# A change to a kernel

A Trainium2 kernel in raw Bass. Each change is traced through the code before it is run; then its result is given, and at the end why.

## The inputs

From the reference program:

~~~python
D_MODEL = 1024
BATCH = 1
SEQ = 256
DEPTH = 2
N_HEADS = 8
N_KV_HEADS = 2
HEAD_DIM = 64
ATTN_WIDTH = N_HEADS * HEAD_DIM
KV_WIDTH = N_KV_HEADS * HEAD_DIM
WINDOW = 128
BLOCK = 128
ROPE_DIM = HEAD_DIM // 4
ROPE_THETA = 500000.0
CONV_WIDTH = D_MODEL - ATTN_WIDTH
CONV_K = 3
MIX_WIDTH = ATTN_WIDTH + CONV_WIDTH
IN_WIDTH = ATTN_WIDTH + 2 * KV_WIDTH + 3 * CONV_WIDTH
SPLITS = (ATTN_WIDTH, ATTN_WIDTH + KV_WIDTH, ATTN_WIDTH + 2 * KV_WIDTH,
          ATTN_WIDTH + 2 * KV_WIDTH + CONV_WIDTH, ATTN_WIDTH + 2 * KV_WIDTH + 2 * CONV_WIDTH)
N_EXPERT_GROUPS = 4
EXPERTS_PER_GROUP = 8
N_EXPERTS = N_EXPERT_GROUPS * EXPERTS_PER_GROUP
TOP_K = 2
D_EXPERT = 512
MOE_BLOCK = 256
EPS = 1e-6
NEG_INF = -1e30
HEAD_DIM_2 = 128
ATTN_WIDTH_2 = N_HEADS * HEAD_DIM_2
IDX_HEADS = 16
IDX_DIM = 64
TOPK_MAX = 256
Q_BLOCK = 128
D_RNN = 1408
RNN_BLOCKS = 16
RNN_BLOCK_DIM = D_RNN // RNN_BLOCKS
CONV_WIDTH_2 = 4
LRU_C = 8.0
ROPE_THETA_2 = 10000.0
NORM_EPS = 1e-6
def setup_inputs(seed=0):
    out = dict(first_inputs(seed))
    for name, value in second_inputs(seed + 1).items():
        if name != "x":
            out[name + "_2"] = value
    return out
def setup_inputs(seed=0):
    import zlib
    import numpy as np
    out = dict(_drawn_inputs(seed))
    spreads = {}
    factors = {'attn_sink': 8.0,
     'norm_conv_out': 3.192,
     'b_router_group': 6.436,
     'b_router_expert': 4.127,
     'norm_g_2': 2.76,
     'conv_b_2': 3.291,
     'b_rg_2': 8.0,
     'b_ig_2': 8.0,
     'final_g_2': 2.78}
    for name, (base, spread) in spreads.items():
        noise = np.random.default_rng([zlib.crc32(name.encode()), seed]).standard_normal(out[name].shape)
        drawn = base * np.exp(spread * noise) if base else spread * noise
        out[name] = __import__('jax').numpy.asarray(drawn.astype(out[name].dtype))
    for name, factor in factors.items():
        out[name] = (out[name] * factor).astype(out[name].dtype)
    return out
~~~

## The kernel

This version passes the check below. Parts that the changes do not touch are left out, as marked.

~~~python
from contextlib import ExitStack
import numpy as np
import concourse.bass as bass
from concourse import mybir
F32 = mybir.dt.float32
I32 = mybir.dt.int32
ALU = mybir.AluOpType
ACT = mybir.ActivationFunctionType
AX = mybir.AxisListType
P = 128
SEQ = 256
NT = SEQ // P
D = 1024
KD = D // P
DEPTH = 2
EPS = 1e-6
NEG = -1e30
TAKEN = -3e38
HEADS = 8
HD1 = 64
KVH = 2
QW = HEADS * HD1
KVW = KVH * HD1
CW = D - QW
IN1 = QW + 2 * KVW + 3 * CW
ROT1 = 8
GROUPS = 4
PER_GROUP = 8
NE = GROUPS * PER_GROUP
DE = 512
FE = DE // P
SLOTS = 64
ROUNDS = SEQ // SLOTS
ROUTER_W = GROUPS + NE
HD2 = 128
AW2 = HEADS * HD2
IH = 16
ID = 64
TOPK = min(256, SEQ // 4)
RNN = 1408
RT = RNN // P
RB = 16
RBD = RNN // RB
LRU_C = 8.0
TAPS2 = 4
Q2, K2, V2, GA2, IQ2 = 0, 1024, 2048, 3072, 4096
IK2 = IQ2 + IH * ID
XR2 = IK2 + ID + IH
GR2 = XR2 + RNN
MA2 = GR2 + RNN
MB2 = MA2 + D
IN2 = MB2 + D
BETWEEN = 2 * DEPTH
SECOND = BETWEEN + 1
FINAL = SECOND + DEPTH
RING = 6
EXTRA = 2
SLOT_F = 4096
BANKS = 8
MOE_BANKS = 4
BLOCK_PAIRS = [(j, i) for j in range(RT) for i in range(RT)
               if i * P < -(-(j + 1) * P // RBD) * RBD and (i + 1) * P > (j * P // RBD) * RBD]
NBP = len(BLOCK_PAIRS)
COLS = {}
_at = 0
for _name, _n in [("g_attn", 4), ("g_conv", 4), ("conv1", 12), ("conv2", TAPS2 * RT), ("conv2_b", RT),
                  ("b_rg", RT), ("b_ig", RT), ("lam", RT)]:
    COLS[_name] = (_at, _n)
    _at += _n
NCOLS = _at
NROPE1 = NT * (HEADS + KVH) * ROT1
INV2 = HD2 // 2 + ID // 2
TWO_PI_PARTS = (6.28125, 0.0019340515136718750, 1.2556659146999e-6)
ROUNDER = 12582912.0
BESIDE_HEAD = [[("u", 1), ("gc", 2)], [("u", 2)], [("gc", 3)], [("u", 3), ("gb", 0)], [("gb", 1), ("gb", 2)], [("gb", 3)],
               [("out1", 0)], [("out1", 1)]]
OUT1 = [(0, 0, 1), (0, 1, 1), (0, 0, 0), (0, 1, 0), (1, 0, 1), (1, 0, 0), (1, 1, 1), (1, 1, 0)]
def psum_tiles():
    names = []
    for layer in range(DEPTH):
        names += [("hT", 2 * layer, j) for j in range(4)]
        names += [("q", layer, t) for t in range(NT)] + [("kv", layer, t) for t in range(NT)]
        names += [("gc", layer, j) for j in range(2)]
# ... lines 84 to 91 left out
        names += [("out1", layer, i) for i in range(2, 8)]
        names += [("hT", 2 * layer + 1, j) for j in range(4)]
        names += [("logits", layer, 0), ("rank", layer, 0), ("gather", layer, 0), ("gather", layer, 1)]
    for layer in range(DEPTH):
        names += [("hT", SECOND + layer, j) for j in range(4)]
        names += [("xr", layer, j) for j in range(6)]
        for c in range(15):
# ... lines 99 to 115 left out
TILE = psum_tiles()
assert len(TILE) == max(TILE.values()) + 1
class Steps:
    def __init__(self, eng, own, base=None):
        self.eng, self.own, self.base, self.n, self.last = eng, own, base or {}, {}, None
    def value(self, sem):
        n = self.n.get(sem.name, 0)
        return self.base[sem.name] + n if sem.name in self.base else n
    def __call__(self, ins, sem=None):
        sem = sem or self.own
        ins.then_inc(sem, 1)
        self.n[sem.name] = self.n.get(sem.name, 0) + 1
        self.last = (sem, self.value(sem))
    def marks(self, ins, sem, value):
        ins.then_inc(sem, 1)
        self.last = (sem, value)
    def settle(self):
        if self.last is not None:
            self.eng.wait_ge(*self.last)
def program(nc, x_in, cols_in, rows_in, rope1_in, gains_in, router_in, w_in, w_out, w_gate, w_up, w_down,
            positions, w_in2, w_lru, w_oa, w_or, w_o, out, upto=99):
    with ExitStack() as ctx:
        def sem(name):
            return ctx.enter_context(nc.semaphore(name))
        ring = ctx.enter_context(nc.sbuf_tensor("ring", [P, RING, SLOT_F], F32))
        x = ctx.enter_context(nc.sbuf_tensor("x", [P, NT, D], F32))
        h = ctx.enter_context(nc.sbuf_tensor("h", [P, NT, D], F32))
        hT = ctx.enter_context(nc.sbuf_tensor("hT", [P, KD, SEQ], F32))
        ident = ctx.enter_context(nc.sbuf_tensor("ident", [P, P], F32))
        ones = ctx.enter_context(nc.sbuf_tensor("ones", [P, P], F32))
        zeros = ctx.enter_context(nc.sbuf_tensor("zeros", [P, P], F32))
        before = ctx.enter_context(nc.sbuf_tensor("before", [P, P], F32))
        iota_i = ctx.enter_context(nc.sbuf_tensor("iota_i", [P, SLOTS], I32))
        iota_f = ctx.enter_context(nc.sbuf_tensor("iota_f", [P, SLOTS], F32))
        cols = ctx.enter_context(nc.sbuf_tensor("cols", [P, DEPTH, NCOLS], F32))
        rows = ctx.enter_context(nc.sbuf_tensor("rows", [P, DEPTH * (ROUTER_W + HEADS) + INV2], F32))
        gain = ctx.enter_context(nc.sbuf_tensor("gain", [P, D], F32))
        ang = ctx.enter_context(nc.sbuf_tensor("ang", [P, NT, INV2], F32))
        cos2 = ctx.enter_context(nc.sbuf_tensor("cos2", [P, NT, INV2], F32))
        sin2 = ctx.enter_context(nc.sbuf_tensor("sin2", [P, NT, INV2], F32))
        pos_i = ctx.enter_context(nc.sbuf_tensor("pos_i", [P, NT], I32))
        pos_f = ctx.enter_context(nc.sbuf_tensor("pos_f", [P, NT], F32))
        decay = ctx.enter_context(nc.sbuf_tensor("decay", [P, DEPTH, RT], F32))
        lam_t = ctx.enter_context(nc.sbuf_tensor("lam_t", [P, 4, DEPTH, RT], F32))
        power = ctx.enter_context(nc.sbuf_tensor("power", [P, 4], F32))
        stat = ctx.enter_context(nc.sbuf_tensor("stat", [P, 64], F32))
        small = ctx.enter_context(nc.sbuf_tensor("small", [P, 15, NT, NE], F32))
        causal = ctx.enter_context(nc.sbuf_tensor("causal", [P, 3 * P], F32))
        top8 = ctx.enter_context(nc.sbuf_tensor("top8", [P, 16], F32))
        trips_i = ctx.enter_context(nc.sbuf_tensor("trips_i", [P, 2], I32))
        WORK = 18240
        work = ctx.enter_context(nc.sbuf_tensor("work", [P, WORK], F32))
        top = {}
        def carve(phase, *shape):
            n = int(np.prod(shape))
            at = top.get(phase, 0)
            top[phase] = at + n
            assert top[phase] <= WORK, (phase, top[phase])
            v = work[:, at:at + n]
            if len(shape) == 2:
                v = v.rearrange("p (a b) -> p a b", a=shape[0])
            if len(shape) == 3:
                v = v.rearrange("p (a b c) -> p a b c", a=shape[0], b=shape[1])
            return v
# ... lines 180 to 209 left out
        def gathered(b, half):
            return xg[:, b * KD + half * KD // 2:b * KD + (half + 1) * KD // 2].rearrange("p a b -> p (a b)")
# ... lines 212 to 236 left out
        banks = [ctx.enter_context(nc.psum_tensor(f"bank{b}", [P, 512], F32)) for b in range(BANKS)]
# ... lines 238 to 246 left out
        own_dve = sem("dve_steps")
# ... lines 248 to 269 left out
        SEGS = ["mix0", "moe0", "mix1", "moe1", "b2"]
        w_loaded = {s: [sem(f"w_loaded_{s}_{k}") for k in range(RING + EXTRA)] for s in SEGS}
        moe = [{n: sem(f"moe{l}_{n}") for n in ["picked", "wpicked", "full4", "full5", "full6", "full7", "read4", "read5",
                                                "read6", "read7", "silu", "scattered", "dve", "act", "x_ready"]}
               for l in range(DEPTH)]
# ... lines 275 to 289 left out
        def bank(name):
            return banks[TILE[name] % BANKS]
        def uses(name):
            return TILE[name] // BANKS + 1
        def full(eng, name):
            eng.wait_ge(psum_full[TILE[name] % BANKS], uses(name))
        def emptied(eng, name):
            eng.wait_ge(psum_read[TILE[name] % BANKS], uses(name))
        def col(layer, name, k, rows_=slice(0, P)):
            a, n = COLS[name]
            return cols[rows_, layer, a + k:a + k + 1]
        SINK0 = DEPTH * ROUTER_W
        INV0 = SINK0 + DEPTH * HEADS
        def mixer_piece(j):
            return (j + RING - 1) % RING
        def mixer_count(j):
            return 32 if j == RING else 16
        MIX_PIECES = [("in", 0, QW), ("in", QW, 2 * KVW), ("in", QW + 2 * KVW + CW, CW),
                      ("in", QW + 2 * KVW + 2 * CW, CW), ("in", QW + 2 * KVW, CW), ("out", 0, 512), ("out", 512, 512)]
        MIX_LAST = [("q", 1), ("kv", 1), ("gc", 3), ("u", 3), ("gb", 3), ("out1", 3), ("out1", 7)]
# ... lines 310 to 325 left out
        PXR, PROPE, PV, PLRU, PGR, PGA, PMB, PMA, PO = 0, 3, 10, 12, 14, 17, 19, 25, 29
        def piece(slot, k, n):
            words = ring[:, slot, 0:k * n] if slot < RING else extra[:, slot - RING, 0:k * n]
            return words.rearrange("p (k n) -> p k n", k=k)
        T_COMB, T_GU, T_NEXT, T_HID, T_OUT, PAIR_TILES = 0, 1, 3, 5, 6, 8
        MOE_TILES = 4 * PAIR_TILES
        PER_BANK = MOE_TILES // MOE_BANKS
        PER_PAIR = 6
        TURN = 4 * PER_PAIR
        MOE_RING = RING + EXTRA
        ROUND_TRIPS = TURN // MOE_RING
        assert TURN % MOE_RING == 0
        def piece_last(n):
            pair, idx = n // PER_PAIR, n % PER_PAIR
            return PAIR_TILES * pair + (T_GU, T_GU, T_GU + 1, T_GU + 1, T_OUT + 1, T_OUT + 1)[idx]
        block = ctx.enter_context(nc.Block())
        @block.sync
        def _(sp):
# ... lines 344 to 347 left out
            def left_by_experts(layer, slot):
                m = piece_last(TURN - MOE_RING + slot)
                sp.wait_ge(moe[layer][f"full{4 + m % 4}"], last_turn * PER_BANK + (m // 4 + 1))
            def mixer(layer):
                for j, (kind, c0, n) in enumerate(MIX_PIECES):
                    slot = mixer_piece(j)
                    if j == RING:
                        full(sp, ("q", layer, 1))
                    elif layer > 0:
                        left_by_experts(layer - 1, slot)
                    src = (w_in if kind == "in" else w_out)[layer].rearrange("(k p) n -> p k n", p=P)
                    sp.dma_start(piece(slot, KD, n), src[:, :, c0:c0 + n]).then_inc(w_loaded[f"mix{layer}"][slot], 16)
            def expert_piece(layer, e0, n):
                p, idx, slot = n // PER_PAIR, n % PER_PAIR, n % MOE_RING
                e = e0 + (2 * p + (idx % 2 if idx >= 4 else idx // 2))
                if idx >= 4:
                    src = w_down[layer].rearrange("e (k p) n -> e p k n", p=P)
                    dst = piece(slot, FE, D)
                else:
                    src = (w_gate if idx % 2 == 0 else w_up)[layer].rearrange("e (k p) n -> e p k n", p=P)
                    dst = piece(slot, KD, DE)
                sp.dma_start(dst, src[e]).then_inc(w_loaded[f"moe{layer}"][slot], 16)
            def experts(layer):
                for n in range(TURN):
# ... lines 372 to 376 left out
                    else:
                        m = piece_last(n - MOE_RING)
                        sp.wait_ge(moe[layer][f"full{4 + m % 4}"], m // 4 + 1)
                    expert_piece(layer, 0, n)
                sp.wait_ge(trips_ready, layer + 1)
                last = sp.value_load(trips_i[0:1, 1:2], min_val=GROUPS - 1, max_val=GROUPS * ROUNDS - 1)
                with sp.Fori(0, last) as i:
                    g = ((i + 1) % GROUPS) * PER_GROUP
                    for n in range(TURN):
                        m = piece_last((n - MOE_RING) % TURN)
                        sp.wait_ge(moe[layer][f"full{4 + m % 4}"],
                                   i * PER_BANK + (m // 4 + 1 + (PER_BANK if n >= MOE_RING else 0)))
                        expert_piece(layer, g, n)
# ... lines 390 to 418 left out
        def _(pool):
            S = Steps(pool, own_pool)
# ... lines 421 to 441 left out
            def inverse_root(src, dst, n):
                pool.tensor_tensor(dst, src, power[:, 0:n], ALU.pow).then_inc(rstd_ready, 1)
            def inverse_rms(stage):
                for t in range(NT):
                    pool.wait_ge(mean_ready, NT * stage + t + 1)
                    inverse_root(stat[:, 2 + t:3 + t], stat[:, 4 + t:5 + t], 1)
# ... lines 448 to 474 left out
        def _(act):
            S = Steps(act, own_act)
            def load_gain(stage):
                if stage > 0:
                    act.wait_ge(h_ready, 2 * stage)
                act.dma_start(gain[:], gains_in[stage]).then_inc(gain_loaded, 16)
            def square(stage, t):
                S(act.activation(h[:, t], x[:, t], ACT.Square, accum_out=stat[:, t:t + 1]), sumsq_ready)
            def even_hT(stage):
                for j in (0, 2):
                    full(act, ("hT", stage, j))
                    act.copy(hT[:, 2 * j:2 * j + 2].rearrange("p a b -> p (a b)"), bank(("hT", stage, j))[:]
                             ).then_inc(psum_read[TILE[("hT", stage, j)] % BANKS], 1)
            def empty(name, dst, src, func=ACT.Copy, **kw):
                full(act, name)
                act.activation(dst, src, func, **kw).then_inc(psum_read[TILE[name] % BANKS], 1)
            load_gain(0)
            act.dma_start(cos1, rope1_in[:, 0]).then_inc(rope1_loaded, 16)
# ... lines 493 to 496 left out
            def second_block_tables():
                act.wait_ge(consts_loaded, 48)
                act.wait_ge(lam_in, 1)
                act.activation(lam_t[:, 1], lam_t[:, 0], ACT.Exp, scale=-1.0).then_inc(lam_exp, 1)
                act.wait_ge(angles_ready, 1)
                S(act.activation(sin2[:], sin2[:], ACT.Sin))
                S(act.activation(cos2[:], cos2[:], ACT.Sin), tables2_ready)
            for layer in range(DEPTH):
                if layer > 0:
                    for t in range(NT):
                        act.wait_ge(moe[layer - 1]["x_ready"], t + 1)
                        square(2 * layer, t)
                even_hT(2 * layer)
# ... lines 510 to 516 left out
                def gate_tile(nm, j):
                    if nm in ("gc", "gb"):
                        empty((nm, layer, j), (gc if nm == "gc" else gb)[:, j], bank((nm, layer, j))[:, 0:SEQ])
# ... lines 520 to 525 left out
                def exponentials(hh):
                    act.wait_ge(negmax, layer * HEADS + hh + 1)
                    st = stat[:, 16 + 8 * (hh % 2):24 + 8 * (hh % 2)]
                    for qb in range(NT):
                        S(act.activation(s1[:, hh % 2, qb], s1[:, hh % 2, qb], ACT.Exp, bias=st[:, 2 + qb:3 + qb],
                                         accum_out=st[:, 4 + qb:5 + qb]))
                    S(act.activation(st[:, 6:8], st[:, 2:4], ACT.Exp,
                                     bias=rows[:, SINK0 + layer * HEADS + hh:SINK0 + layer * HEADS + hh + 1]), exps)
                def convolved(f):
                    act.wait_ge(conv_out, 4 * layer + f + 1)
                    S(act.activation(sq[:, 4 + f], yc[:, f], ACT.Square))
                    S(act.activation(yT[:, 4 + f], yc[:, f], ACT.Copy, scale=col(layer, "g_conv", f)), conv_sq)
# ... lines 538 to 565 left out
                if layer == DEPTH - 1:
                    full(act, ("rank", layer, 0))
                    act.dma_start(gain_second, gains_in[SECOND]).then_inc(gain_second_loaded, 16)
                empty(("gather", layer, 0), gathered(0, 0), bank(("gather", layer, 0))[:])
                act.wait_ge(trips_ready, layer + 1)
                n = act.value_load(trips_i[0:1, 0:1], min_val=GROUPS, max_val=GROUPS * ROUNDS)
                M = moe[layer]
                with act.Fori(0, n) as i:
                    def m_full(m):
                        act.wait_ge(M[f"full{4 + m % 4}"], i * PER_BANK + (m // 4 + 1))
                    def m_bank(m):
                        return banks[4 + m % 4]
# ... lines 578 to 594 left out
            for t in range(NT):
                act.wait_ge(moe[DEPTH - 1]["x_ready"], t + 1)
                square(BETWEEN, t)
            for layer in range(DEPTH):
# ... lines 599 to 652 left out
                def exponentials2(hh):
                    act.wait_ge(negmax2, layer * HEADS + hh + 1)
                    st = stat[:, 16 + 8 * (hh % 2):24 + 8 * (hh % 2)]
                    b = hh % 2
                    S(act.activation(s2[:, b, 0:P], s2[:, b, 0:P], ACT.Exp, bias=st[:, 2:3], accum_out=st[:, 4:5]))
                    S(act.activation(s2[:, b, P:], s2[:, b, P:], ACT.Exp, bias=st[:, 3:4], accum_out=st[:, 5:6]), exps2)
                act.wait_ge(hidden_ready, layer + 1)
                def gate(hh):
                    empty(("ga", layer, hh), ga_all[:, hh], bank(("ga", layer, hh))[:, 0:SEQ])
# ... lines 662 to 683 left out
        def _(dve):
            S = Steps(dve, own_dve)
            def normalise(stage, t, dst=h):
# ... lines 687 to 693 left out
                else:
                    dve.wait_ge(gain_loaded, 16 * (stage + (stage < SECOND)))
                S(dve.scalar_tensor_tensor(out=dst[:, t], in0=x[:, t], scalar=stat[:, 4 + t:5 + t],
                                           in1=gain_second if stage == SECOND else gain[:],
                                           op0=ALU.mult, op1=ALU.mult), h_ready)
            def odd_hT(stage):
                for j in (1, 3):
                    name = ("hT", stage, j)
                    full(dve, name)
                    dve.tensor_copy(hT[:, 2 * j:2 * j + 2].rearrange("p a b -> p (a b)"), bank(name)[:]
                                    ).then_inc(psum_read[TILE[name] % BANKS], 1)
            for t in range(NT):
                dve.wait_ge(x_loaded[t], 16)
# ... lines 707 to 783 left out
                def gated_input(j):
                    name = ("u", layer, j)
                    emptied(dve, ("gc", layer, j))
                    full(dve, name)
                    S.settle()
                    S.marks(dve.tensor_tensor(cu[:, j, 1:SEQ + 1], bank(name)[:, 0:SEQ], gc[:, j], ALU.mult),
                            psum_read[TILE[name] % BANKS], uses(name))
# ... lines 791 to 804 left out
                def weights(hh):
                    st = stat[:, 16 + 8 * (hh % 2):24 + 8 * (hh % 2)]
                    dve.wait_ge(exps, layer * HEADS + hh + 1)
                    S(dve.tensor_tensor(st[:, 4:6], st[:, 4:6], st[:, 6:8], ALU.add))
                    S.settle()
                    S(dve.reciprocal(st[:, 4:6], st[:, 4:6]))
                    S.settle()
                    for qb in range(NT):
                        S(dve.tensor_scalar(s1[:, hh % 2, qb], s1[:, hh % 2, qb], st[:, 4 + qb:5 + qb], None, ALU.mult),
                          probs if qb == NT - 1 else None)
# ... lines 815 to 841 left out
            def pick_first(dst, src, mx, idx, wide, far):
                n = src.shape[-1]
                S(dve.tensor_tensor(dst, src, mx.unsqueeze(2).to_broadcast([P, NT, n]), ALU.is_equal))
                S.settle()
                S(dve.scalar_tensor_tensor(out=wide, in0=dst, scalar=-far, in1=idx, op0=ALU.mult, op1=ALU.add))
                S.settle()
                S(dve.tensor_reduce(stat[:, 42:44], wide, AX.X, ALU.min))
                S.settle()
                S(dve.tensor_tensor(dst, wide, stat[:, 42:44].unsqueeze(2).to_broadcast([P, NT, n]), ALU.is_equal))
                S.settle()
# ... lines 852 to 918 left out
            def turns(layer):
                S.settle()
                for r in range(1, ROUNDS):
                    S(dve.tensor_scalar(stat[:, 50 + r:51 + r], stat[:, 50:51], float(SLOTS * r), float(GROUPS),
                                        ALU.is_gt, ALU.mult))
                S.settle()
                S(dve.tensor_reduce(stat[:, 54:55], stat[:, 51:50 + ROUNDS], AX.X, ALU.add))
                S.settle()
                S(dve.tensor_scalar(trips_i[:, 1:2], stat[:, 54:55], float(GROUPS - 1), None, ALU.add))
                S(dve.tensor_scalar(trips_i[:, 0:1], stat[:, 54:55], float(GROUPS), None, ALU.add), trips_ready)
                S.settle()
            def experts(layer):
                M = moe[layer]
                def picks(T, g):
                    slots = small[:, 14, :, bass.ds(g, PER_GROUP)]
                    for t in range(NT):
                        T(dve.tensor_tensor(pick[:, t], iota_f[:].unsqueeze(1).to_broadcast([P, PER_GROUP, SLOTS]),
                                            slots[:, t].unsqueeze(2).to_broadcast([P, PER_GROUP, SLOTS]), ALU.is_equal))
                    T.settle()
                    T(dve.tensor_scalar(slots, slots, -float(SLOTS), None, ALU.add), M["picked"])
                def weighted_picks(T, g):
                    gates = small[:, 12, :, bass.ds(g, PER_GROUP)]
                    T.settle()
                    for t in range(NT):
                        T(dve.tensor_tensor(wpick[:, t], pick[:, t],
                                            gates[:, t].unsqueeze(2).to_broadcast([P, PER_GROUP, SLOTS]), ALU.mult),
                          M["wpicked"] if t == NT - 1 else None)
                    T.settle()
# ... lines 947 to 950 left out
                full(dve, name)
                dve.tensor_copy(gathered(0, 1), bank(name)[:]).then_inc(psum_read[TILE[name] % BANKS], 1)
                n = dve.value_load(trips_i[0:1, 0:1], min_val=GROUPS, max_val=GROUPS * ROUNDS)
                STEPS = 3
                with dve.Fori(0, n) as i:
                    T = Steps(dve, M["dve"], {M["dve"].name: i * STEPS, M["picked"].name: i + 1,
                                              M["wpicked"].name: i + 1})
                    next_group = ((i + 1) % GROUPS) * PER_GROUP
                    def m_full(m):
                        dve.wait_ge(M[f"full{4 + m % 4}"], i * PER_BANK + (m // 4 + 1))
                    def m_bank(m):
                        return banks[4 + m % 4]
# ... lines 963 to 989 left out
                        S(dve.tensor_tensor(xs, banks[2 * t + hf][:], xs, ALU.add), M["x_ready"] if hf else None)
                for t in range(NT):
                    normalise(2 * layer + 2, t, h if layer + 1 < DEPTH else x)
            def second(layer):
# ... lines 994 to 1098 left out
                def logits(hh):
# ... lines 1100 to 1105 left out
                    S.marks(dve.scalar_tensor_tensor(out=s2[:, b], in0=bank(name)[:, 0:3 * P], scalar=HD2 ** -0.5,
                                                     in1=bias2, op0=ALU.mult, op1=ALU.add),
                            psum_read[TILE[name] % BANKS], uses(name))
                    S.settle()
                    S(dve.tensor_reduce(st[:, 0:1], s2[:, b, 0:P], AX.X, ALU.max))
# ... lines 1111 to 1113 left out
                def weights(hh):
                    st = stat[:, 16 + 8 * (hh % 2):24 + 8 * (hh % 2)]
                    b = hh % 2
                    dve.wait_ge(exps2, layer * HEADS + hh + 1)
                    S(dve.reciprocal(st[:, 4:6], st[:, 4:6]))
                    S.settle()
                    S(dve.tensor_scalar(s2[:, b, 0:P], s2[:, b, 0:P], st[:, 4:5], None, ALU.mult))
                    S(dve.tensor_scalar(s2[:, b, P:], s2[:, b, P:], st[:, 5:6], None, ALU.mult), probs2)
                def attended(hh):
                    name = ("Y2", layer, hh)
                    full(dve, name)
                    S.marks(dve.tensor_copy(qT[:, hh], bank(name)[:, 0:SEQ]), psum_read[TILE[name] % BANKS], uses(name))
                logits(0)
                weights(0)
# ... lines 1128 to 1138 left out
                for j in range(8):
                    name = ("mb", layer, j)
                    dve.wait_ge(sig_ready, layer * 16 + j + 1)
                    S.marks(dve.tensor_tensor(merged[:, j], sig[j % 2], bank(name)[:, SEQ:], ALU.mult),
                            psum_read[TILE[name] % BANKS], uses(name))
                for j in range(8):
                    name = ("ma", layer, j)
                    dve.wait_ge(sig_ready, layer * 16 + 8 + j + 1)
                    S.settle()
                    S.marks(dve.tensor_tensor(pT2[:, 0, 0:SEQ], sig[j % 2], bank(name)[:, SEQ:], ALU.mult),
                            psum_read[TILE[name] % BANKS], uses(name))
                    S.settle()
                    S(dve.tensor_tensor(merged[:, j], merged[:, j], pT2[:, 0, 0:SEQ], ALU.add), merged_ready)
                for i in range(4):
# ... lines 1153 to 1155 left out
                    xs = x[:, t, pc * 512:(pc + 1) * 512]
                    S.marks(dve.tensor_tensor(xs, bank(name)[:], xs, ALU.add), psum_read[TILE[name] % BANKS], uses(name))
                    if pc == 1:
                        S.settle()
# ... lines 1160 to 1162 left out
                odd_hT(2 * layer + 1)
                router(layer)
                experts(layer)
            S(dve.tensor_scalar(causal[:, 0:P], before[:], NEG, None, ALU.mult))
            S(dve.memset(causal[:, P:2 * P], 0.0))
            S(dve.tensor_scalar(causal[:, 2 * P:], before[:], NEG, None, ALU.mult))
            S.settle()
            for t in range(NT):
                normalise(SECOND, t)
            for layer in range(DEPTH):
                second(layer)
        @block.tensor
        def _(pe):
            def claim(name):
                if TILE[name] >= BANKS:
                    pe.wait_ge(psum_read[TILE[name] % BANKS], uses(name) - 1)
            def done(mm, name):
                mm.then_inc(psum_full[TILE[name] % BANKS], 1)
            def turn_h(stage):
                for t in range(NT):
                    pe.wait_ge(h_ready, NT * stage + t + 1)
                    for j in range(4):
                        name = ("hT", stage, j)
                        if t == 0:
                            claim(name)
                        for k in range(2):
                            f = 2 * j + k
                            mm = pe.transpose(bank(name)[:, k * SEQ + t * P:k * SEQ + (t + 1) * P],
                                              h[:, t, f * P:(f + 1) * P], ident[:])
                        if t == NT - 1:
                            done(mm, name)
                for j in range(4):
                    emptied(pe, ("hT", stage, j))
            def by_token(name, w, n, t):
                claim(name)
                for k in range(KD):
                    mm = pe.matmul(bank(name)[:, 0:n], hT[:, k, t * P:(t + 1) * P], w[:, k, 0:n],
                                   start=(k == 0), stop=(k == KD - 1))
                done(mm, name)
            def by_feature(dst, w, f, rhs=None, nk=KD):
                rhs = hT if rhs is None else rhs
                for k in range(nk):
                    mm = pe.matmul(dst, w[:, k, f * P:(f + 1) * P], rhs[:, k], start=(k == 0), stop=(k == nk - 1))
                return mm
            def gather(dst, half, pair):
                for kk in range(KD // 2):
                    k = half * KD // 2 + kk
                    for t in range(NT):
                        mm = pe.matmul(dst[:, kk * P:(kk + 1) * P], h[:, t, k * P:(k + 1) * P],
                                       pick[:, t, 2 * pair:2 * pair + 2].rearrange("p a b -> p (a b)"),
                                       start=(t == 0), stop=(t == NT - 1))
                return mm
            pe.wait_ge(masks_ready, 1)
            for layer in range(DEPTH):
                seg = f"mix{layer}"
                def arrive(j):
                    pe.wait_ge(w_loaded[seg][mixer_piece(j)], mixer_count(j))
                    return piece(mixer_piece(j), KD, MIX_PIECES[j][2])
                turn_h(2 * layer)
                w = arrive(0)
                for t in range(NT):
                    by_token(("q", layer, t), w, 512, t)
                w = arrive(1)
                for t in range(NT):
                    by_token(("kv", layer, t), w, 2 * KVW, t)
                def gate_tile(nm, j):
                    w_ = arrive({"gc": 2, "u": 3, "gb": 4}[nm])
                    name = (nm, layer, j)
                    claim(name)
                    done(by_feature(bank(name)[:, 0:SEQ], w_, j), name)
                gate_tile("gc", 0)
                gate_tile("gc", 1)
                pe.wait_ge(roped1, layer + 1)
                for j in range(3):
                    name = ("qkT", layer, j)
                    claim(name)
                    for k in range(2):
                        for t in range(NT):
# ... lines 1241 to 1246 left out
                def scores(hh):
                    name = ("S1", layer, hh)
                    claim(name)
                    r = slice(64 * (hh % 2), 64 * (hh % 2) + 64)
                    kk = kT1[r, 0 if hh % 2 == hh // 4 else 1]
                    for qb in range(NT):
                        mm = pe.matmul(bank(name)[:, qb * SEQ:(qb + 1) * SEQ], qT1[r, hh // 2, qb * P:(qb + 1) * P], kk,
                                       start=True, stop=True)
                    done(mm, name)
                def mixer_out(i):
                    hf, t, part = OUT1[i]
                    name = ("out1", layer, i)
                    w_ = arrive(5 + hf)
                    claim(name)
                    for j in range(4):
                        mm = pe.matmul(bank(name)[:], yT[:, 4 * part + j, t * P:(t + 1) * P], w_[:, 4 * part + j],
                                       start=(j == 0), stop=(j == 3))
                    done(mm, name)
                scores(0)
                gate_tile("u", 0)
                for hh in range(HEADS):
                    if hh + 1 < HEADS:
                        scores(hh + 1)
                    name = ("PT1", layer, hh)
                    claim(name)
                    pe.wait_ge(probs, layer * HEADS + hh + 1)
                    for kb in range(NT):
# ... lines 1274 to 1285 left out
                    if hh % 2 == 0:
                        claim(yn)
                    r = slice(64 * (hh % 2), 64 * (hh % 2) + 64)
                    v0 = QW + KVW + (hh // 4) * HD1
                    for kb in range(NT):
                        mm = pe.matmul(bank(yn)[r, 0:SEQ], qkv[:, kb, v0:v0 + HD1], pT1[:, hh % 2, kb],
                                       start=(kb == 0), stop=(kb == NT - 1))
                    if hh % 2 == 1:
                        done(mm, yn)
                for j in range(4):
                    emptied(pe, ("Y1", layer, j))
                name = ("ss", layer, 0)
                claim(name)
                for part in range(2):
                    for t in range(NT):
                        o = (2 * part + t) * P
                        for j in range(4):
                            mm = pe.matmul(bank(name)[:, o:o + P], sq[:, 4 * part + j, t * P:(t + 1) * P], ones[:],
                                           start=(j == 0), stop=(j == 3))
                done(mm, name)
                for i in range(2, 8):
                    mixer_out(i)
                turn_h(2 * layer + 1)
                pe.wait_ge(router_loaded, 16 * (layer + 1))
                name = ("logits", layer, 0)
                claim(name)
                for t in range(NT):
                    for k in range(KD):
                        mm = pe.matmul(bank(name)[:, t * P:(t + 1) * P], hT[:, k, t * P:(t + 1) * P], w_router[:, k],
                                       start=(k == 0), stop=(k == KD - 1))
                done(mm, name)
                pe.wait_ge(assign_ready, layer + 1)
                name = ("rank", layer, 0)
                claim(name)
                A = small[:, 10]
                pe.matmul(bank(name)[:, 0:NE], before[:], A[:, 0], start=True, stop=True)
                pe.matmul(bank(name)[:, NE:2 * NE], before[:], A[:, 1], start=True, stop=False)
                pe.matmul(bank(name)[:, NE:2 * NE], ones[:], A[:, 0], start=False, stop=True)
                pe.matmul(bank(name)[:, 2 * NE:3 * NE], ones[:], A[:, 0], start=True, stop=False)
                mm = pe.matmul(bank(name)[:, 2 * NE:3 * NE], ones[:], A[:, 1], start=False, stop=True)
                done(mm, name)
                pe.wait_ge(moe[layer]["picked"], 1)
                for half in range(2):
                    name = ("gather", layer, half)
                    claim(name)
                    done(gather(bank(name), half, 0), name)
                M = moe[layer]
                seg = f"moe{layer}"
                last_static = TILE[("gather", layer, 1)]
                for b in range(BANKS):
                    n_b = last_static // BANKS + (1 if b <= last_static % BANKS else 0)
                    pe.wait_ge(psum_read[b], n_b)
                for b in range(4):
                    pe.matmul(banks[b][:], zeros[:], x[:, 0, 0:512], start=True, stop=True, skip_group_check=True)
                pe.wait_ge(trips_ready, layer + 1)
                n = pe.value_load(trips_i[0:1, 0:1], min_val=GROUPS, max_val=GROUPS * ROUNDS)
                with pe.Fori(0, n) as i:
                    def m_claim(m):
                        if m >= MOE_BANKS:
                            pe.wait_ge(M[f"read{4 + m % 4}"], i * PER_BANK + m // 4)
                    def m_emptied(m):
                        pe.wait_ge(M[f"read{4 + m % 4}"], i * PER_BANK + (m // 4 + 1))
                    def m_bank(m):
                        return banks[4 + m % 4]
                    def m_done(mm, m):
                        mm.then_inc(M[f"full{4 + m % 4}"], 1)
                    def weights_in(p, idx):
                        n = PER_PAIR * p + idx
                        pe.wait_ge(w_loaded[seg][n % MOE_RING], (i * ROUND_TRIPS + (n // MOE_RING + 1)) * 16)
                        return piece(n % MOE_RING, *((KD, DE) if idx < 4 else (FE, D)))
                    def scatter(p):
                        b = p % 2
                        for m in (T_COMB, T_OUT, T_OUT + 1):
                            m_emptied(PAIR_TILES * p + m)
                        for t in range(NT):
                            for hf in range(2):
                                mm = pe.matmul(banks[2 * t + hf][:], comb[:, b, t * P:(t + 1) * P],
                                               ysb[:, b, hf * 512:(hf + 1) * 512], start=False, stop=True,
                                               skip_group_check=True)
                        return mm
                    for p in range(4):
# ... lines 1367 to 1378 left out
                        for side in range(2):
# ... lines 1380 to 1383 left out
                            for k in range(KD):
                                lhs = xg[:, b * KD + k, side * SLOTS:(side + 1) * SLOTS]
                                pe.matmul(m_bank(m)[gate, :], lhs, wg[:, k], start=(k == 0), stop=(k == KD - 1),
                                          skip_group_check=True)
                                mu = pe.matmul(m_bank(m)[up, :], lhs, wu[:, k], start=(k == 0), stop=(k == KD - 1),
                                               skip_group_check=True)
                            m_done(mu, m)
                        if p > 0:
# ... lines 1392 to 1394 left out
                        for half in range(2):
                            m = m0 + T_NEXT + half
                            m_claim(m)
                            m_done(gather(m_bank(m), half, (p + 1) % 4), m)
                        m = m0 + T_HID
                        m_claim(m)
# ... lines 1401 to 1404 left out
                        m_done(mm, m)
                        m_claim(m0 + T_OUT)
                        m_claim(m0 + T_OUT + 1)
                        wd = [weights_in(p, 4), weights_in(p, 5)]
                        m_emptied(m)
                        for f in range(FE):
                            for hf in range(2):
                                for side in range(2):
                                    r = slice(64 * side, 64 * side + 64)
                                    mm = pe.matmul(m_bank(m0 + T_OUT + hf)[r, :],
                                                   hidT[:, b, f * P + 64 * side:f * P + 64 * side + 64],
                                                   wd[side][:, f, hf * 512:(hf + 1) * 512],
                                                   start=(f == 0), stop=(f == FE - 1), skip_group_check=True)
                                    if f == FE - 1 and side == 1:
                                        m_done(mm, m0 + T_OUT + hf)
                    scatter(3).then_inc(M["scattered"], 1)
                    for half in range(2):
                        m_emptied(PAIR_TILES * 3 + T_NEXT + half)
            pe.wait_ge(moe[DEPTH - 1]["x_ready"], NT)
            for layer in range(DEPTH):
                def arrive2(j):
                    at = layer * NB2 + j
                    kind, _, n = B2_PIECES[j]
                    pe.wait_ge(w_loaded["b2"][at % RING], 16 * (at // RING + 1))
                    if kind == "lru":
                        return ring[:, at % RING, 0:n].rearrange("p (b n) -> p b n", n=P)
                    return piece(at % RING, RT if kind == "or" else KD, n)
                turn_h(SECOND + layer)
                def rnn_inputs(nm, p0):
                    for j in range(6):
                        if j % 2 == 0:
                            w_ = arrive2(p0 + j // 2)
                        name = (nm, layer, j)
                        claim(name)
                        for f in range(min(2, RT - 2 * j)):
                            mm = by_feature(bank(name)[:, f * SEQ:(f + 1) * SEQ], w_, 2 * (j % 2) + f)
                        done(mm, name)
                rnn_inputs("xr", PXR)
                def turn_rope(c):
                    name = ("ropeT", layer, c)
                    claim(name)
                    pe.wait_ge(roped2, 14 * layer + c + 1)
                    for k in range(4 if c < 12 else 1):
                        mm = pe.transpose(bank(name)[:, k * P:(k + 1) * P], roped[:, c % 4, k * P:(k + 1) * P], ident[:])
                    done(mm, name)
                for c in range(15):
# ... lines 1451 to 1465 left out
                for j in range(0, 12, 2):
                    names = [("dots", layer, j), ("dots", layer, j + 1)]
                    for n_ in names:
                        claim(n_)
                    cnt, w_ = (4, P) if j < 4 else (2, SEQ)
                    for k in range(cnt):
                        for odd in range(2):
# ... lines 1473 to 1477 left out
                            mm = pe.matmul(bank(names[odd])[:, k * w_:(k + 1) * w_], iqT[r, hd // 2, qb * P:(qb + 1) * P],
                                           ikT[r, 0:w_], start=True, stop=True)
                            if k == cnt - 1:
                                done(mm, names[odd])
                wr, wi = arrive2(PLRU), arrive2(PLRU + 1)
                pe.wait_ge(conv2_done, layer + 1)
                for j in range(RT):
                    name = ("gates", layer, j)
                    claim(name)
                    mine = [(n, i) for n, (jj, i) in enumerate(BLOCK_PAIRS) if jj == j]
                    for g, wg_ in enumerate((wr, wi)):
# ... lines 1489 to 1493 left out
                def scores2(hh):
                    name = ("S2", layer, hh)
                    claim(name)
                    pe.matmul(bank(name)[:, 0:P], qT[:, hh, 0:P], kT[:, hh, 0:P], start=True, stop=True)
                    mm = pe.matmul(bank(name)[:, P:3 * P], qT[:, hh, P:], kT[:, hh], start=True, stop=True)
                    done(mm, name)
                for c in range(8):
# ... lines 1501 to 1503 left out
                def gate(hh):
                    name = ("ga", layer, hh)
                    w_ = arrive2(PGA + hh // 4)
                    claim(name)
                    done(by_feature(bank(name)[:, 0:SEQ], w_, hh % 4), name)
                scores2(0)
                gate(0)
                for hh in range(HEADS):
                    if hh + 1 < HEADS:
                        scores2(hh + 1)
                    name = ("PT2", layer, hh)
                    claim(name)
                    pe.wait_ge(probs2, layer * HEADS + hh + 1)
                    b = hh % 2
# ... lines 1518 to 1558 left out
def _columns(v):
    return v.reshape(-1, P).T
def _block_diagonal(w):
    whole = np.zeros((RNN, RNN), w.dtype)
    for b in range(RB):
        whole[b * RBD:(b + 1) * RBD, b * RBD:(b + 1) * RBD] = w[b]
    return np.concatenate([whole[i * P:(i + 1) * P, j * P:(j + 1) * P] for j, i in BLOCK_PAIRS], axis=1)
def kernel(**inputs):
# ... lines 1567 to 1574 left out
    def inverse_frequencies(theta, dim):
        return (f(theta) ** (-np.arange(0, dim, 2, dtype=f) / f(dim))).astype(f)
# ... lines 1577 to 1597 left out
    args = {k: nc.dram_tensor(f"{k}_dram", v.shape, mybir.dt.from_np(v.dtype), kind="ExternalInput").ap()
            for k, v in arrays.items()}
    out = nc.dram_tensor("out_dram", (SEQ, D), F32, kind="ExternalOutput").ap()
# ... lines 1601 to 1604 left out
~~~

## The check

Each version is built for the chip and then run in the instruction-level simulator with its race detector on. The run must end, and the outputs must be finite and agree with the reference within bounds. A version can fail by a data race, a semaphore race, a deadlock, NaN or inf, wrong values, a read of memory that it has not written, or a refusal by the build. The simulator fills memory that was never written with NaN and refuses most reads of bytes that still belong to an earlier tile.

## Change 1, to the kernel above

~~~diff
--- before.py
+++ after.py
@@ -57,6 +57,7 @@
 EXTRA = 2
 SLOT_F = 4096
 BANKS = 8
+IDLE_START, IDLE_EXPERTS, IDLE_MIXER, IDLE_BETWEEN, IDLE_ROUTER, IDLE_PICKS = 16, 18, 12, 36, 22, 9
 MOE_BANKS = 4
 BLOCK_PAIRS = [(j, i) for j in range(RT) for i in range(RT)
                if i * P < -(-(j + 1) * P // RBD) * RBD and (i + 1) * P > (j * P // RBD) * RBD]
@@ -1178,7 +1179,12 @@
                     pe.wait_ge(psum_read[TILE[name] % BANKS], uses(name) - 1)
             def done(mm, name):
                 mm.then_inc(psum_full[TILE[name] % BANKS], 1)
-            def turn_h(stage):
+            def keep_clock(name, n):
+                claim(name)
+                for _ in range(n):
+                    pe.matmul(bank(name)[:, 0:P], zeros[:], ones[:], start=True, stop=True)
+            def turn_h(stage, idle):
+                keep_clock(("hT", stage, 0), idle)
                 for t in range(NT):
                     pe.wait_ge(h_ready, NT * stage + t + 1)
                     for j in range(4):
@@ -1218,7 +1224,7 @@
                 def arrive(j):
                     pe.wait_ge(w_loaded[seg][mixer_piece(j)], mixer_count(j))
                     return piece(mixer_piece(j), KD, MIX_PIECES[j][2])
-                turn_h(2 * layer)
+                turn_h(2 * layer, IDLE_START if layer == 0 else IDLE_EXPERTS)
                 w = arrive(0)
                 for t in range(NT):
                     by_token(("q", layer, t), w, 512, t)
@@ -1305,7 +1311,7 @@
                 done(mm, name)
                 for i in range(2, 8):
                     mixer_out(i)
-                turn_h(2 * layer + 1)
+                turn_h(2 * layer + 1, IDLE_MIXER)
                 pe.wait_ge(router_loaded, 16 * (layer + 1))
                 name = ("logits", layer, 0)
                 claim(name)
@@ -1314,9 +1320,9 @@
                         mm = pe.matmul(bank(name)[:, t * P:(t + 1) * P], hT[:, k, t * P:(t + 1) * P], w_router[:, k],
                                        start=(k == 0), stop=(k == KD - 1))
                 done(mm, name)
+                name = ("rank", layer, 0)
+                keep_clock(name, IDLE_ROUTER)
                 pe.wait_ge(assign_ready, layer + 1)
-                name = ("rank", layer, 0)
-                claim(name)
                 A = small[:, 10]
                 pe.matmul(bank(name)[:, 0:NE], before[:], A[:, 0], start=True, stop=True)
                 pe.matmul(bank(name)[:, NE:2 * NE], before[:], A[:, 1], start=True, stop=False)
@@ -1324,6 +1330,7 @@
                 pe.matmul(bank(name)[:, 2 * NE:3 * NE], ones[:], A[:, 0], start=True, stop=False)
                 mm = pe.matmul(bank(name)[:, 2 * NE:3 * NE], ones[:], A[:, 1], start=False, stop=True)
                 done(mm, name)
+                keep_clock(("gather", layer, 0), IDLE_PICKS)
                 pe.wait_ge(moe[layer]["picked"], 1)
                 for half in range(2):
                     name = ("gather", layer, half)
@@ -1420,7 +1427,6 @@
                     scatter(3).then_inc(M["scattered"], 1)
                     for half in range(2):
                         m_emptied(PAIR_TILES * 3 + T_NEXT + half)
-            pe.wait_ge(moe[DEPTH - 1]["x_ready"], NT)
             for layer in range(DEPTH):
                 def arrive2(j):
                     at = layer * NB2 + j
@@ -1429,7 +1435,10 @@
                     if kind == "lru":
                         return ring[:, at % RING, 0:n].rearrange("p (b n) -> p b n", n=P)
                     return piece(at % RING, RT if kind == "or" else KD, n)
-                turn_h(SECOND + layer)
+                if layer == 0:
+                    keep_clock(("hT", SECOND, 0), IDLE_BETWEEN)
+                    pe.wait_ge(moe[DEPTH - 1]["x_ready"], NT)
+                turn_h(SECOND + layer, 0 if layer == 0 else IDLE_MIXER)
                 def rnn_inputs(nm, p0):
                     for j in range(6):
                         if j % 2 == 0:
~~~

### Trace

1. The hunks in order.
 - New constants: idle matmul counts 16, 18, 12, 36, 22, 9.
 - New `keep_clock(name, n)`: `claim(name)`, then n matmuls of `zeros` by `ones` into `bank(name)[:, 0:P]` with `start=True`, no semaphore increment. `turn_h` calls it on `("hT", stage, 0)` before the `h_ready` wait.
 - Mixer `turn_h(2 * layer, 16 or 18)`: stages 0 and 2.
 - `turn_h(2 * layer + 1, 12)`: stages 1 and 3.
 - `rank`: claim and 22 idle matmuls ahead of `assign_ready`.
 - `gather 0`: 9 idle matmuls ahead of `picked`.
 - `pe.wait_ge(moe[DEPTH - 1]["x_ready"], NT)` removed from directly after the first block's layers.
 - In the second block, layer 0 runs 36 idle matmuls on `("hT", SECOND, 0)`, then that wait, then `turn_h(SECOND, 0)`; layer 1 gets 12.

2. Operand legality. `zeros` and `ones` are [128,128] F32 in SBUF, the output is 128 fp32 columns = 512 B of a 2048 B bank. TensorE may read SBUF and write PSUM, and K = M = N = 128. Legal. No new buffer is allocated.

3. Who writes `zeros` and `ones` before stage 0? The first use is now after `pe.wait_ge(masks_ready, 1)`. The lines that fill the masks and raise `masks_ready` are left out, so nothing is guessed. The earlier code read `zeros` only before the expert loop, so this is a new early read, carried as a small open item.

4. Which banks? `psum_tiles` is partly left out, but TensorE's code names the tiles, and `assert len(TILE) == max(TILE.values()) + 1` makes the numbers contiguous. Per first-block layer: hT 4, q 2, kv 2, gc 4, qkT 3, S1 8, PT1 8, u 4, gb 4, Y1 4, ss 1, out1 8, hT 4, logits, rank and two gathers 4. Sum: 60. The printed tail (`out1` 2 to 7, hT, logits, rank, gather, gather) gives for layer 0: out1 46 to 51, hT 52 to 55, logits 56, rank 57, gathers 58 and 59. Layer 1 is 60 to 119. `("hT", SECOND, 0)` is then 120.

5. Stages 0 and 1. Stage 0: tile 0, `TILE[name] >= BANKS` is false, no wait, bank 0 is fresh. Stage 1: tile 52, bank 4, waits `psum_read[4] >= 6`, the reader of tile 44. That tile was issued earlier by TensorE and its reader needs nothing that TensorE issues after this claim, so moving the claim ahead of `h_ready` forms no cycle. Does the idle output spoil the transposes? They follow in TensorE order and overwrite; the Trainium skill's PSUM page says matmuls complete in program order and that a transpose of 1- or 2-byte elements never accumulates. These are fp32, but `pe.transpose` starts its own output, and even an addition would add to the product of `zeros`, which is 0. Closed.

6. `rank`, layer 0: tile 57, bank 1, waits `psum_read[1] >= 7`, the reader of tile 49. Layer 1: tile 117, bank 5, waits 14, tile 109. The true rank groups each begin with `start=True`, so the idle zeros in columns 0:128 are replaced in 0:96. The `assign_ready` wait still precedes the first read of `A`. Closed by `pe.wait_ge(assign_ready, layer + 1)`.

7. `gather 0`: tile 58, bank 2, waits 7; layer 1: tile 118, bank 6, waits 14. The second `claim` in the half loop repeats a satisfied wait and decrements nothing. `gather` starts each 128-column part with `start=(t == 0)`. `picked` still precedes reads of `pick`. No fault there.

8. Stage 2, after layer 0's expert loop. The original order reached `claim` only after `h_ready`, which comes after DVE has folded the expert sums into `x`. Now 18 matmuls run first. Tile 60 is bank 4, waiting `psum_read[4] >= 7`. That counter does not know the experts' use of bank 4, so what does? Expert tile m uses bank 4 + m % 4; those in bank 4 end with m = 28. The loop closes with `m_emptied(PAIR_TILES * 3 + T_NEXT + half)`, m = 27 and 28, on every trip. So bank 4 is drained after the last trip. The sums in banks 0 to 3 are not touched by bank 4 writes. Safe.

9. The same question after layer 1's loop: tile 120 is bank 120 % 8 = 0, `uses` is 16, so the claim is `psum_read[0] >= 15`. Tile 112 is the 15th use of bank 0, and the static drain loop before the experts already waited for it: `last_static` = 119, so n_b = 14 + 1 = 15 for every bank. The claim passes at once.

10. What lives in bank 0 then? `scatter` accumulates into `banks[2 * t + hf]`, banks 0 to 3, and its last matmul raises `M["scattered"]`. DVE then reads with `dve.tensor_tensor(xs, banks[2 * t + hf][:], xs, ALU.add)`, raising `x_ready` when hf = 1. The t = 0, hf = 0 read covers all 512 columns of bank 0. These reads raise no `psum_read`.

11. Does any TensorE wait sit between the last `scatter(3)` and the idle matmuls? Apart from the claim of step 9, which passes at once, only `m_emptied(27)` and `m_emptied(28)`, which concern banks 7 and 4. `x_ready >= 2` now comes after `keep_clock(("hT", SECOND, 0), IDLE_BETWEEN)`. So 36 `start=True` matmuls write columns 0:128 of bank 0 while DVE is due to read, or is reading, that bank. If the write lands first, the sums of token block 0 in those columns become 0; if it overlaps, the PSUM page calls it a bank collision, since TensorE writing and VectorE reading the same bank and quadrant must be held apart by a semaphore. No increment orders DVE's read before the write on any schedule.

12. Could the count be off because of the unseen names? Only a start bank in 4 to 7 would avoid the sums. The count rests on the tiles that TensorE's printed code and the `BESIDE_HEAD` table name; two layers of 60 give 120. Stage 2 falling on bank 4, exactly one the loop drains, fits the same count.

13. Remaining: `turn_h(SECOND, 0)` adds only a repeated claim. `turn_h(SECOND + 1, 12)` claims a tile whose previous occupant is read through the ordinary `psum_read`; no expert sums exist there. Closed.

14. Ranking. The unordered write to bank 0 against DVE's read of the last layer's expert sums is present on every schedule; wrong values would be its consequence, but the race detector should meet the conflict first. The early read of `zeros` remains only an unprinted detail. The forecast is a data race on PSUM bank 0 between the experts and the second block.

Verdict before the run: it fails with a data race (chance of passing: 4 in 100).

### Result

The version failed with a data race.

~~~text
PsumBankConflict: PSUM bank conflict (core 0): DVE READ(bank0) and the earlier PE WRITE(bank0) both use PSUM bank 0, partitions 0-31, and nothing orders them: the earlier instruction is PE instruction #3148 and engine DVE is only synchronized with PE instructions through #3138.
Prior Instruction I-5796 :  PE Matmult out=[dt.float32@bank0_set:[[512, 128], [1, 128]]] in=[dt.float32@ones_set:[[128, 128], [1, 128]], dt.float32@zeros_set:[[128, 128], [1, 128]]] start_tensor_calc=True stop_tensor_calc=True tile_size=(128, 128) tile_position=(0, 0) 
Current Instruction I-2672 : DVE TensorTensor wait:S[moe1_scattered]>=R[DVE_tmp_load_trips_i_2553] out=[dt.float32@x_set:[[2048, 128], [1, 512]]] in=[dt.float32@bank0_set:[[512, 128], [1, 512]], dt.float32@x_set:[[2048, 128], [1, 512]]] op=AluOpType.add  update:S[dve_steps]++1
~~~

## Trying a fix

Steps 10 and 11 found this: PE #3148, an idle matmul of `keep_clock(("hT", SECOND, 0), IDLE_BETWEEN)`, writes bank 0 before DVE's I-2672 adds it into `x`; DVE is synchronized only through #3138. The 36 matmuls need a drained bank outside 0 to 3.

~~~diff
--- before.py
+++ after.py
@@ -1437,5 +1437,5 @@
                     return piece(at % RING, RT if kind == "or" else KD, n)
                 if layer == 0:
-                    keep_clock(("hT", SECOND, 0), IDLE_BETWEEN)
+                    keep_clock(("xr", 0, 0), IDLE_BETWEEN)
                     pe.wait_ge(moe[DEPTH - 1]["x_ready"], NT)
                 turn_h(SECOND + layer, 0 if layer == 0 else IDLE_MIXER)
~~~

`("xr", 0, 0)` is tile 124, bank 4. Its claim needs `psum_read[4] >= 15`, which the static drain already met, and `m_emptied(28)` covers the last expert tile there. The `x_ready` wait still precedes every write to banks 0 to 3. The later claim for `xr` repeats a satisfied wait. The chief risk is a fault in the second block, at `turn_h(SECOND + 1, 12)`, which the stopped run never reached; its ordinary reader count makes that small. Chance of passing: 93 in 100.

The patched version passed the check.

The run confirms the forecast; the patched version was not run on a chip. The patch cures the fault: all 36 idle matmuls still come before the `x_ready` wait and write bank 4, so no overlap and no part of the change is given up. "Every write to banks 0 to 3" holds for the second block only, because `scatter` writes them earlier. Tile 124 rests on the layout inferred in steps 4 and 12, and the lines that raise `read4` are left out. The passing run agrees with both. No other printed place needs mending.

## Why change 1 failed

The deciding rule is the Trainium skill's PSUM page: a TensorE write and a VectorE access to one bank and quadrant need ordering. Before the change, `pe.wait_ge(moe[DEPTH - 1]["x_ready"], NT)` stood ahead of the second block's first PSUM write. A chip would be exposed too: an overlap raises `PSUM_COLLISION`, and a write that lands first replaces sums with zeros. No chip run was made.

The trace in hindsight. The verdict was right. Steps 9 to 11 decided it, and a recount gives the same tiles, claims and drain counts.

Step 12 inferred the layout with `psum_tiles` partly left out; the bank that the message names agrees with it. Step 3's doubt about early reads of `zeros` rested on left-out lines; the patched version still makes those reads and passes, which settles it for the simulator only. Step 5 assumed, without a printed line, that `pe.transpose` starts its own output, and that the reader of tile 44 needs nothing that TensorE issues after the claim.

Step 8's clearance of stage 2 holds: tile 60 is in bank 4, drained through m = 28, and the patched version keeps that placement ahead of `h_ready`. The repair rests on the same drain, after layer 1's loop. Step 13's clearance of `turn_h(SECOND + 1, 12)` agrees with the passing run. The trace lists stage 3 in step 1 but never clears its 12 idle matmuls. They write tile 112, in bank 0, after a claim of `psum_read[0] >= 14`, the reader of tile 104. Layer 0's expert sums in that bank were read before the `h_ready` of stage 2, so the placement is sound.

To carry over. When filler matmuls are moved ahead of a wait, work out the physical bank they write and check that some wait still ahead of them follows that bank's last reader. The claim tests `psum_read`, which the reads of the expert sums in banks 0 to 3 do not raise. Those reads are ordered by `x_ready`, or by the later `h_ready`, and change 1 put the fillers ahead of both.
